# A change to a kernel

A Trainium2 kernel in raw Bass. Each change is traced through the code before it is run; then its result is given, and at the end why.

## The inputs

From the reference program:

~~~python
D_MODEL = 1024
BATCH = 1
SEQ = 256
DEPTH = 1
MIX_WIDTH = D_MODEL
CONV_WIDTH = MIX_WIDTH // 2
FFT_WIDTH = MIX_WIDTH - CONV_WIDTH
GROUP_DIM = 64
CONV_HEADS = CONV_WIDTH // GROUP_DIM
FFT_GROUPS = FFT_WIDTH // GROUP_DIM
IN_PROJ_WIDTH = 3 * CONV_WIDTH + FFT_WIDTH
CONV_K = 3
MEM_LEN = 256
XATTN_HEADS = 4
XATTN_HEAD_DIM = D_MODEL // XATTN_HEADS
N_EXPERTS = 32
TOP_K = 4
D_EXPERT = D_MODEL
SWIGLU_LIMIT = 7.0
SWIGLU_ALPHA = 1.702
ROW_BLOCK = 128
EPS = 1e-5
DEPTH_2 = 4
N_MIXERS = 3
ROPE_THETA = 500000.0
EPS_2 = 1e-6
Q_BLOCK = 128
MASK_VALUE = -1e30
A_HEADS = 8
A_HEAD_DIM = D_MODEL // A_HEADS // 2
A_V_DIM = 2 * A_HEAD_DIM
A_ROT = A_HEAD_DIM // 4
B_HEADS = 16
B_Q_RANK = 384
B_KV_RANK = 256
B_NOPE = 64
B_ROPE = 32
B_V = 64
C_GROUPS = ((128, 1), (512, 4), (2048, 16))
C_HEADS = 16
C_HEAD_DIM = 64
C_ROT = C_HEAD_DIM // 4
C_BLOCK = 64
FFN_DIM = -(-8 * D_MODEL // (3 * 256)) * 256
N_A = (DEPTH_2 + 2) // 3
N_B = (DEPTH_2 + 1) // 3
N_C = DEPTH_2 // 3
def setup_inputs(seed=0):
    out = dict(first_inputs(seed))
    for name, value in second_inputs(seed + 1).items():
        if name != "x":
            out[name + "_2"] = value
    return out
def setup_inputs(seed=0):
    import zlib
    import numpy as np
    out = dict(_drawn_inputs(seed))
    spreads = {}
    factors = {'norm_xattn': 8.0,
     'b_gate_up': 3.304,
     'b_down': 2.682,
     'final_norm_2': 2.829,
     'a_lambda_q2_2': 3.265,
     'a_subln_2': 3.262,
     'b_q_norm_2': 8.0,
     'b_kv_norm_2': 8.0}
    for name, (base, spread) in spreads.items():
        noise = np.random.default_rng([zlib.crc32(name.encode()), seed]).standard_normal(out[name].shape)
        drawn = base * np.exp(spread * noise) if base else spread * noise
        out[name] = jnp.asarray(drawn.astype(out[name].dtype))
    for name, factor in factors.items():
        out[name] = (out[name] * factor).astype(out[name].dtype)
    return out
~~~

## The kernel

This version passes the check below. Parts that the changes do not touch are left out, as marked.

~~~python
import math
import numpy as np
import concourse.bass as bass
from concourse import mybir
from contextlib import ExitStack
F32 = mybir.dt.float32
F32R = mybir.dt.float32r
I32 = mybir.dt.int32
ALU = mybir.AluOpType
ACT = mybir.ActivationFunctionType
AX = mybir.AxisListType
D = 1024
S = 256
P = 128
KB = D // P
NT = S // P
HALF = D // 2
CB = HALF // P
# ... lines 19 to 32 stand in the diff
    cols = []
    def put(name, a):
        a = np.asarray(a, np.float64).reshape(P, -1)
        CONST[name] = (sum(c.shape[1] for c in cols), a.shape[1])
        cols.append(a)
# ... lines 38 to 46 stand in the diff
    put("cs_b", rope_table(32, 0, 16))
    q, k = np.arange(S)[:, None], np.arange(S)[None, :]
    near = np.abs(q - k) <= 64
# ... lines 50 to 78 left out
CONSTS = const_table()
# ... lines 80 to 92 left out
N_PRE = 28
# ... lines 94 to 104 left out
N_POST = _at
def program(nc, x, mem, consts, dft, params, pre, post, router, bgu, bdown, wgu, wdn, out):
    ctx = ExitStack()
    with ctx:
        def sb(name, shape, dt=F32):
            return ctx.enter_context(nc.sbuf_tensor(name, shape, dt))
# ... lines 111 to 116 stand in the diff
        hid_lo = sb("hid_lo", [P, 4, S], F32R)
        w_hi = sb("w_hi", [P, SR, UW], F32R)
        w_lo = sb("w_lo", [P, SR, UW], F32R)
        ring = sb("ring", [P, R, UW])
        con = sb("con", [P, CONSTS.shape[1]])
        par = sb("par", [P, NPARAM])
        big_at = -(-nc.sbuf_base // 32) * 32
        big = sb("big", [P, 9 * 2048])
# ... lines 125 to 127 left out
        root = sb("root", [P, S])
        rstd = sb("rstd", [P, S])
        eps1 = sb("eps1", [P, 1])
# ... lines 131 to 136 stand in the diff
            return con[:, a:a + n]
        def g(name, k=0):
            return par[:, PARAM[name] + k:PARAM[name] + k + 1]
        def blocks(a, w=S):
            return a.rearrange("p (b n) -> p b n", n=w)
        def f32(a):
            return a.bitcast(F32)
        def area(at, n):
            return big[:, at * 256:(at + n) * 256]
        ones, ident = c("ones"), c("ident")
        s_x, s_mem, s_const = sem("x_loaded"), sem("mem_loaded"), sem("const_loaded")
# ... lines 148 to 156 stand in the diff
        s_osp = sem("att_out_rounded")
        s_evac = sem("tile_evacuated")
        s_xadd = sem("residual_added")
        s_sq, s_sum, s_root, s_rstd, s_norm = (sem(n) for n in ("norm_squared", "norm_summed", "norm_root", "norm_rstd", "norm_ready"))
        s_link = sem("dve_step")
        s_raw, s_rot = sem("rope_raw"), sem("rope_rotated")
        s_fpq, s_fpe, s_fy = sem("fft_seq_done"), sem("fft_seq_copied"), sem("fft_group_done")
        s_sc, s_max, s_exp, s_prob, s_tr, s_pt, s_pv, s_o = (sem("att_" + n) for n in ("scores", "max", "exp", "prob", "turned", "probt", "pv", "out"))
        s_sig = sem("ffn_sigmoid")
        s_out = sem("out_written")
# ... lines 167 to 174 left out
        POST_PH = Phase(post_in, post_hi, post_lo, post_done, N_POST)
# ... lines 176 to 180 left out
        def split_act(act, ph, u, i=0, per=0):
# ... lines 182 to 188 left out
        def split_dve(dve, ph, u, i=0, per=0):
# ... lines 190 to 194 left out
        def wait_unit(pe, ph, u, i=0, per=0):
            pe.wait_ge(ph.lo, u + 1 + i * per)
        def products(pe, out, w, x, k0, k1, start, stop, **kw):
            for k in range(k0, k1):
                (wh, wl), (xh, xl) = w(k), x(k)
                pe.matmul(out, wh, xh, start=start and k == k0, stop=False, **kw)
                pe.matmul(out, wh, xl, start=False, stop=False, **kw)
                mm = pe.matmul(out, wl, xh, start=False, stop=stop and k == k1 - 1, **kw)
            return mm
# ... lines 204 to 214 left out
        def norm_ready(eng, j, k=None):
# ... lines 216 to 268 left out
        link = Link()
# ... lines 270 to 280 left out
        def project(pe, ph, u, t, kind, src, kc=KB, i=0, per=0, tper=None):
# ... lines 282 to 285 left out
            for h in range(2):
                if kind == "T":
                    mm = products(pe, o[:, h * S:(h + 1) * S], lambda k: (wh[:, k, h * P:(h + 1) * P], wl[:, k, h * P:(h + 1) * P]), lambda k: src[k], 0, kc, True, True)
                else:
                    mm = products(pe, o[:, h * S:(h + 1) * S], lambda k: (src[k][0][:, h * P:(h + 1) * P], src[k][1][:, h * P:(h + 1) * P]), lambda k: (wh[:, k, :], wl[:, k, :]), 0, kc, True, True)
            mm.then_inc(ph.done, 1)
        def tile_done(eng, ph, u, i=0, per=0):
# ... lines 293 to 316 left out
            STAGES.append(dict(pe=pe, act=act, dve=dve, sp=sp))
        def loads(ph, dram, u0, n, width=UW):
            def run(sp):
# ... lines 320 to 327 stand in the diff
            def run(act):
                for u in range(u0, u0 + n):
                    split_act(act, ph, u + SR)
            return run
        def copy_stage(name, ph, dram, u0, kinds, src, src_ready, dests, kc=KB):
# ... lines 333 to 373 left out
        def attention(name, heads, groups, twins, q, k, v, pv_parts, o_dst, scale, ready, masks=None, coef=None, o_free=None):
# ... lines 375 to 385 left out
            W = groups * S
# ... lines 387 to 410 left out
            def turn(pe, h):
                pe.wait_ge(s_prob, base["prob"] + h + 1)
                if groups > 1 and h >= 1:
                    pe.wait_ge(s_pt, base["pt"] + h)
                if groups == 1 and h >= 2:
                    pe.wait_ge(s_pt, base["pt"] + h - 1)
                for ch in range(W // P):
                    for t in range(NT):
                        mm = pe.transpose(tbank(h, ch // 2)[:, (ch % 2) * S + t * P:(ch % 2) * S + (t + 1) * P],
                                          pr(h)[:, t, ch * P:(ch + 1) * P], ident)
                mm.then_inc(s_tr, 1)
# ... lines 422 to 494 left out
            def turned(act, h):
                act.wait_ge(s_tr, base["tr"] + h + 1)
                if h >= 1:
                    act.wait_ge(s_pv, base["pv"] + h)
                for j in range(groups):
                    ins = act.activation(probt[:, j * 512:(j + 1) * 512], tbank(h, j)[:, :], ACT.Copy)
                ins.then_inc(s_pt, 1)
# ... lines 502 to 539 left out
        def rope_stage(name, ph, dram, u0, spec, src, src_ready, rot, tabs, kc=KB, times=1, step=0):
# ... lines 541 to 771 left out
        def first_splits(ph, sp=None):
# ... lines 773 to 819 left out
        n_conv = norm_stage("conv", yc, (his[0:4], los[0:4]), ("g_conv", 0), HALF, eps1, lambda eng, k: eng.wait_ge(s_conv, 1), lambda dve: dve.wait_ge(pre_done, 16))
        n_fft = norm_stage("fft", yf, (his[4:8], los[4:8]), ("g_fft", 0), HALF, eps1, lambda eng, k: eng.wait_ge(s_fpe, CB + k + 1), none)
# ... lines 822 to 824 left out
        o_n = attention("xattn", 4, 1, 1,
# ... lines 826 to 828 left out
                        lambda n: (ht[:, 2 * n:2 * n + 2, :], hl[:, 2 * n:2 * n + 2, :]), 256 ** -0.5, lambda pe: pe.wait_ge(s_evac, t_q))
        t = resid_stage("w_o", PRE_PH, pre, PRE["w_o"], hts, lambda pe, o_n=o_n: pe.wait_ge(s_o, o_n))
# ... lines 831 to 929 stand in the diff
                for q_ in range(2):
                    for k in range(4):
                        mm = pe.transpose(bank[4 + 2 * t_ + q_][:, k * P:(k + 1) * P], hm[:, 4 * q_ + k, t_ * P:(t_ + 1) * P], ident)
                    mm.then_inc(s_ht, 1)
            pe.wait_ge(s_mc, 48)
            rw = rtr_s[:, :].rearrange("p (k n) -> p k n", n=E)
            for t_ in range(NT):
                for k in range(KB):
                    mm = pe.matmul(bank[1][:, t_ * E:(t_ + 1) * E], hm[:, k, t_ * P:(t_ + 1) * P], rw[:, k, :], start=(k == 0), stop=(k == KB - 1))
            mm.then_inc(s_lg, 1)
            pe.wait_ge(s_gt, 1)
# ... lines 941 to 1019 stand in the diff
                act.activation(h2[:, q_ // 2, (q_ % 2) * 512:(q_ % 2 + 1) * 512], bank[4 + q_][:, :], ACT.Copy).then_inc(s_h2, 1)
            act.wait_ge(s_lm, 1)
            for t_ in range(NT):
# ... lines 1023 to 1082 stand in the diff
            for t_ in range(NT):
                ins = dve.max(top8[:, t_, :], logit[:, t_, :])
            link(ins, dve)
            for t_ in range(NT):
                dve.tensor_scalar(st_[:, 4 + t_:5 + t_], top8[:, t_, 0:1], -1.0, None, ALU.mult).then_inc(s_lm, 1) if t_ else \
# ... lines 1088 to 1090 left out
            for t_ in range(NT):
                ins = dve.tensor_scalar(more[:, t_, :], logit[:, t_, :], top8[:, t_, TOP - 1:TOP], None, ALU.is_gt)
# ... lines 1093 to 1097 left out
            ins = dve.tensor_scalar(st_[:, 0:2], st_[:, 0:2], -1.0, float(TOP), ALU.mult, ALU.add)
            link(ins, dve)
            cur = 0
            for sh in (1, 2, 4, 8, 16):
                link(dve.tensor_tensor(eqs[1 - cur][:, :, 16:48], eqs[cur][:, :, 16:48], eqs[cur][:, :, 16 - sh:48 - sh], ALU.add), dve)
                cur = 1 - cur
            for t_ in range(NT):
# ... lines 1105 to 1110 stand in the diff
            link(dve.tensor_reduce(st_[:, 8:10], gates, AX.X, ALU.add), dve)
            link(dve.reciprocal(st_[:, 10:12], st_[:, 8:10]), dve)
            for t_ in range(NT):
                ins = dve.tensor_scalar(gates[:, t_, :], gates[:, t_, :], st_[:, 10 + t_:11 + t_], None, ALU.mult)
            link(ins, dve)
            dve.memset(over[:, 60:61], 0.0).then_inc(s_gt, 1)
            dve.wait_ge(s_ps, 1)
# ... lines 1118 to 1214 stand in the diff
        sl = dict(sq=sem("subln_squared"), sm=sem("subln_summed"), rt=sem("subln_root"), rd=sem("subln_ready"), nm=sem("subln_scaled"), hi=sem("subln_rounded"))
        sl_n = [0]
        for l in range(4):
            n_a = norm_stage(f"attn{l}", xts, (his, los), ("attn", 8 * l), D, eps2, src_wait, none)
            a_ready = lambda pe, n_a=n_a: norm_ready(pe, n_a)
            if l in (0, 3):
# ... lines 1221 to 1240 left out
                def sub_pe(pe, k=sl_n[0], o_n=o_n):
                    pe.wait_ge(s_o, o_n)
                    for h in range(8):
                        pe.wait_ge(sl["sq"], 8 * k + h + 1)
                        mm = pe.matmul(bank[h // 2][:, (h % 2) * S:(h % 2 + 1) * S], ones, sq[:, h, :], start=True, stop=True)
# ... lines 1246 to 1308 left out
        stage(sp=last_sp)
# ... lines 1310 to 1332 left out
def lay_out(inputs):
# ... lines 1334 to 1349 left out
    def gate_up(w, f):
        return w.reshape(KB, P, 2, f // P, P).transpose(3, 1, 0, 2, 4).reshape(f // P, P, UW)
    def rows(w):
        return w.reshape(-1, 2, P, D).transpose(0, 2, 1, 3).reshape(-1, P, UW)
# ... lines 1354 to 1374 left out
    params = np.concatenate([
        col(a["norm_mix"][0]), col(a["norm_mem"][0]), col(a["norm_xattn"][0]), col(a["norm_ffn"][0]), col(a["norm_final"]),
        col(a["g_conv_out"][0]), col(a["g_fft_out"][0]), col(a["conv_w"][0].reshape(-1)), col(a["attn_norm_2"].reshape(-1)),
        col(a["ffn_norm_2"].reshape(-1)), col(a["final_norm_2"]), col(a["b_q_norm_2"].reshape(-1)), col(a["b_kv_norm_2"].reshape(-1)),
        col(a["a_subln_2"].reshape(-1)), rep(np.concatenate([a["b_router"][0]] * 2)), rep(lam)], 1)
    return {
# ... lines 1381 to 1389 stand in the diff
    import concourse.bacc as bacc
    from concourse.bass_utils import run_bass_kernel_spmd
# ... lines 1392 to 1400 left out
~~~

## The check

Each version is built for the chip and then run in the instruction-level simulator with its race detector on. The run must end, and the outputs must be finite and agree with the reference within bounds. A version can fail by a data race, a semaphore race, a deadlock, NaN or inf, wrong values, a read of memory that it has not written, or a refusal by the build. The simulator fills memory that was never written with NaN and refuses most reads of bytes that still belong to an earlier tile.

## Change 1, to the kernel above

~~~diff
--- before.py
+++ after.py
@@ -19,14 +19,16 @@
 GROUP = 64
 E = 32
 TOP = 4
-CAP = P
-ITEMS = E + 8
+CAP = 64
+LEVELS = S // CAP
+ITEMS = E + 16
 FB = 22
 EPS1, EPS2 = 1e-5, 1e-6
 LIMIT, ALPHA = 7.0, 1.702
 R = 4
 SR = 2
 UW = 2048
+MSLOTS = 12
 MASKED = -1e30
 CONST = {}
 def const_table():
@@ -38,9 +40,10 @@
     put("ones", np.ones((P, P)))
     put("ident", np.eye(P))
     put("before", np.triu(np.ones((P, P)), 1))
-    put("slot", np.tile(np.arange(2 * P), (P, 1)))
-    put("expert", np.arange(P)[:, None])
-    put("mod32", np.arange(P)[:, None] % E == np.arange(E)[None, :])
+    put("slot", np.tile(np.arange(CAP), (P, 2)))
+    put("code", (E + np.arange(P))[:, None])
+    put("expert", (np.arange(P) % E)[:, None])
+    put("limit", (CAP * (1 + np.arange(P) // E))[:, None])
     put("rot_ac", rotation(64, 0, 8))
     put("cs_ac", rope_table(64, 0, 8))
     put("rot_b", rotation(32, 0, 16))
@@ -111,6 +114,7 @@
         def sem(name):
             return ctx.enter_context(nc.semaphore(name))
         xt = sb("xt", [P, KB, S])
+        ht_at = -(-nc.sbuf_base // 32) * 32
         ht = sb("ht_hi", [P, KB, S], F32R)
         hl = sb("ht_lo", [P, KB, S], F32R)
         hid_hi = sb("hid_hi", [P, 4, S], F32R)
@@ -131,6 +135,7 @@
         eps2 = sb("eps2", [P, 1])
         small = sb("small", [P, 64])
         items = sb("items", [1, 1 + 2 * ITEMS], I32)
+        UNIT = UW * 4
         bank = [ctx.enter_context(nc.psum_tensor(f"bank{b}", [P, 512], F32)) for b in range(8)]
         def c(name):
             a, n = CONST[name]
@@ -148,9 +153,8 @@
         s_eps = sem("eps_set")
         pre_in = [sem(f"pre_in{i}") for i in range(R)]
         pre_done, pre_hi, pre_lo = sem("pre_unit_done"), sem("pre_unit_rounded"), sem("pre_unit_split")
-        moe_in = [sem(f"moe_in{i}") for i in range(R)]
-        moe_done = sem("moe_unit_done")
-        moe_over = sem("moe_over")
+        moe_in = [sem(f"moe_in{i}") for i in range(MSLOTS)]
+        moe_used = sem("moe_unit_used")
         post_in = [sem(f"post_in{i}") for i in range(R)]
         post_done, post_hi, post_lo = sem("post_unit_done"), sem("post_unit_rounded"), sem("post_unit_split")
         s_nhi, s_nlo = sem("norm_rounded"), sem("norm_split")
@@ -320,8 +324,6 @@
                 for u in range(u0, u0 + n):
                     if u >= R:
                         sp.wait_ge(ph.lo, u - R + 1)
-                    elif ph is POST_PH and u == 0:
-                        sp.wait_ge(moe_over, 1)
                     sp.dma_start(ring[:, u % R, 0:width], dram[u, :, 0:width]).then_inc(ph.arrived[u % R], 16)
             return run
         def splits_act(ph, u0, n):
@@ -831,99 +833,71 @@
         n_ffn = norm_stage("moe", xts, [area(56 + k, 1) for k in range(KB)], ("norm_ffn", 0), D, eps1, after_tiles(t), none)
         hm = area(56, 8).rearrange("p (k n) -> p k n", n=S)
         h2 = area(0, 8).rearrange("p (t n) -> p t n", t=NT)
-        sel = area(12, 1).rearrange("p (t n) -> p t n", t=NT)
-        selw = area(13, 1).rearrange("p (t n) -> p t n", t=NT)
-        selt = area(14, 1)
-        act_rows = area(16, 4)
-        ys = area(24, 4)
-        cut = area(28, 1).rearrange("p (a n) -> p a n", a=2)
-        u1 = area(29, 1).rearrange("p (a n) -> p a n", a=2)
-        sg = area(30, 1).rearrange("p (a n) -> p a n", a=2)
-        gs = area(31, 1).rearrange("p (a n) -> p a n", a=2)
-        def parts(a, b0, n, w):
-            return a[:, b0:b0 + n, :].rearrange("p k n -> p (k n)").rearrange("p (k n) -> p k n", n=w)
-        xg_hi, xg_lo = parts(ht, 0, 4, CAP), parts(hl, 0, 4, CAP)
-        mh_hi, mh_lo = parts(hid_hi, 0, 4, CAP), parts(hid_lo, 0, 4, CAP)
-        bias_t = parts(ht, 4, 4, 2 * CAP)
-        pick = parts(hl, 4, 1, CAP)[:, 0, :]
-        gt = area(32, 1)
+        gu_s = [area(16 + b, 1) for b in range(2)]
+        hid = area(18, 2).rearrange("p (k n) -> p k n", n=CAP)
+        xg = area(20, 2).rearrange("p (k n) -> p k n", n=CAP)
+        ys = area(22, 2)
+        selt = area(24, 1)
+        sel = area(25, 1)[:, 0:NT * CAP].rearrange("p (t n) -> p t n", t=NT)
+        selw = area(26, 1).rearrange("p (t n) -> p t n", t=NT)
+        g_s, u_s, sg, gs = (area(27 + k, 1).rearrange("p (b n) -> p b n", b=2) for k in range(4))
+        gt = area(31, 1)
+        POS, GATE = 32 * 256, 33 * 256
+        pos_l, gate_l = (big[:, at:at + 256].rearrange("p (t l n) -> p t l n", t=NT, l=LEVELS) for at in (POS, GATE))
+        own_bias = big[:, 34 * 256:34 * 256 + 2 * KB]
+        over = big[:, 35 * 256:35 * 256 + 64]
+        tab = big[:, 35 * 256 + 64:35 * 256 + 65]
+        BGU = 37 * 256
+        bgu_s = big[:, BGU:BGU + E * 2 * KB]
+        rtr_s = area(39, 1)
+        bdn_s = area(52, 4)[0:E, :]
         def rt(k, w=64):
             return big[:, 40 * 256 + k * 64:40 * 256 + k * 64 + w].rearrange("p (t n) -> p t n", t=NT)
         logit, gates, more, equal, chosen, posm, tmp = (rt(k) for k in range(7))
+        NC = (LEVELS - 1) * E
+        chosen_l = big[:, 44 * 256:44 * 256 + NT * NC].rearrange("p (t l n) -> p t l n", t=NT, l=LEVELS - 1)
         top8 = big[:, 47 * 256:47 * 256 + 16].rearrange("p (t n) -> p t n", t=NT)
         st_ = big[:, 47 * 256 + 16:47 * 256 + 32]
         eqs = [big[:, 48 * 256 + k * 96:48 * 256 + k * 96 + 96].rearrange("p (t n) -> p t n", t=NT) for k in range(2)]
-        lim, alim, tab = (big[:, 50 * 256 + 56 + k:50 * 256 + 57 + k] for k in range(3))
-        over = big[:, 50 * 256:50 * 256 + 64]
-        bgu_s = area(51, 4)
-        bdn_s = area(64, 4)[0:E, :]
-        rtr_s = area(55, 1)
+        slots = [ring[:, r, :] for r in range(R)]
+        slots += [nc.alloc_sbuf_tensor_at(f"moe_w{k}", [P, UW], F32, offset=ht_at + UNIT * at)[:, :] for k, at in enumerate((3, 5, 4, 6, 0, 1, 2))]
+        slots += [area(8, 8)]
         fours = [sem(n) for n in ("moe_const", "turned_tokens", "tokens_copied", "logits", "logit_max", "logit_exp", "gate_step", "positions", "item_list", "items_ready")]
         s_mc, s_ht, s_h2, s_lg, s_lm, s_le, s_gt, s_ps, s_il, s_items = fours
-        (m_sel, m_gath, m_xhi, m_xlo, m_tsel, m_selt, m_tab, m_u1, m_cut, m_sig, m_a, m_th, m_hhi, m_hlo, m_ys, m_scat, m_add, m_gs, s_bhi, s_blo) = (
-            sem("moe_" + n) for n in ("selected", "gathered", "rows_rounded", "rows_split", "selection_turned", "selection_copied",
-                                      "table_loaded", "up_clamped", "gate_cut", "sigmoid", "activated", "hidden_turned", "hidden_rounded", "hidden_split",
-                                      "result_copied", "scattered", "added", "gate_times_sigmoid", "bias_rounded", "bias_split"))
-        moe_hi, moe_lo, moe_first = sem("moe_half_rounded"), sem("moe_half_split"), sem("moe_first_half_done")
-        s_gtp, s_gtc, s_bd = sem("gates_turned"), sem("gates_copied"), sem("down_bias_done")
+        (m_sel, m_gath, m_xg, m_bias, m_gue, m_th, m_g, m_u, m_sig, m_gs, m_h, m_ys, m_tsel, m_selt, m_scat, m_add, m_tab) = (
+            sem("moe_" + n) for n in ("selected", "gathered", "rows_copied", "own_bias", "gate_up_copied", "gate_up_turned", "gate_cut", "up_cut",
+                                      "sigmoid", "gate_times_sigmoid", "hidden", "result_copied", "selection_turned", "selection_copied",
+                                      "scattered", "added", "table_loaded"))
+        s_gtp, s_gtc, s_bd, s_bda = sem("gates_turned"), sem("gates_copied"), sem("down_bias_done"), sem("down_bias_added")
         s_big = sem("residual_after_moe")
-        PER = 12
-        HW = UW // 2
-        FREE = 2 * (R - 1)
-        MSR = SR + 1
-        more_hi, more_lo = ([nc.alloc_sbuf_tensor_at(f"{name}{f}", [P, HW], F32R, offset=big_at + 1024 * at)[:, :] for f, at in enumerate(ats)]
-                            for name, ats in (("more_hi", (8, 20)), ("more_lo", (33, 68))))
-        def half(a, l, f):
-            return a[:, l, f * HW:(f + 1) * HW]
-        def half_hi(l, f):
-            return half(w_hi, l % MSR, f) if l % MSR < SR else more_hi[f]
-        def half_lo(l, f):
-            return half(w_lo, l % MSR, f) if l % MSR < SR else more_lo[f]
-        def used_half(eng, l, f, i):
-            if l >= MSR:
-                eng.wait_ge(moe_done if f else moe_first, l - MSR + 1 + i * PER)
-        def round_half(act, l, f, i=0):
-            if f == 0:
-                act.wait_ge(moe_in[l % R], 16 * (l // R + 1) + i * (16 * PER // R))
-            used_half(act, l, f, i)
-            act.activation(half_hi(l, f), half(ring, l % R, f), ACT.Copy).then_inc(moe_hi, 1)
-        def rest_half(dve, l, f, i=0):
-            dve.wait_ge(moe_hi, 2 * l + f + 1 + i * 2 * PER)
-            dve.tensor_tensor(half_lo(l, f), half(ring, l % R, f), f32(half_hi(l, f)), ALU.subtract).then_inc(moe_lo, 1)
-        def gate_up(j):
-            return bank[(4, 5, 2, 3)[j % 4]]
-        def turned(j, n):
-            at = (j // 4 * 2 + j % 2) * P
-            return bank[6 + j // 2 % 2][:, at:at + n * P]
-        def weights(l, f, at, n):
-            return half_hi(l, f)[:, at:at + n], half_lo(l, f)[:, at:at + n]
-        def wait_half(pe, l, f, i=0):
-            pe.wait_ge(moe_lo, FREE + 2 * l + f + 1 + i * 2 * PER)
+        PER = MSLOTS
+        def free_at_start(sp, l):
+            if l < R:
+                sp.wait_ge(pre_lo, N_PRE - R + 1 + (l - N_PRE % R) % R)
+            elif l in (4, 5):
+                sp.wait_ge(pre_done, N_PRE - 1)
+            elif l < 10:
+                sp.wait_ge(pre_done, N_PRE)
         def moe_sp(sp):
-            sp.wait_ge(pre_done, N_PRE)
-            sp.dma_start(bgu_s[:, :], bgu).then_inc(s_mc, 16)
-            sp.dma_start(bdn_s[:, :], bdown).then_inc(s_mc, 16)
+            sp.wait_ge(pre_done, N_PRE - 4)
+            sp.dma_start(bgu_s, bgu).then_inc(s_mc, 16)
             sp.dma_start(rtr_s[:, :], router).then_inc(s_mc, 16)
-            def load(l, i, e):
-                src = wgu[e, l] if l < KB else wdn[e, l - KB]
-                sp.dma_start(ring[:, l % R, :], src).then_inc(moe_in[l % R], 16)
-            for l in range(PER):
-                if l < R:
-                    sp.wait_ge(pre_lo, N_PRE - R + 1 + (l - N_PRE % R) % R)
-                else:
-                    sp.wait_ge(moe_lo, FREE + 2 * (l - R + 1))
-                load(l, 0, 0)
+            for l in (10, 11, 0, 1, 2, 3, 4, 5, 6, 7, 8, 9):
+                if l == 4:
+                    sp.wait_ge(pre_done, N_PRE - 1)
+                    sp.dma_start(bdn_s[:, :], bdown).then_inc(s_mc, 16)
+                free_at_start(sp, l)
+                src = wgu[0, l] if l < KB else wdn[0, l - KB]
+                sp.dma_start(slots[l], src).then_inc(moe_in[l], 16)
             sp.wait_ge(s_items, 1)
             n = sp.value_load(items[0:1, 0:1], min_val=E, max_val=ITEMS - 1)
             with sp.Fori(1, n) as i:
-                e = sp.value_load(items[0:1, bass.ds(i + 1, 1)], min_val=0, max_val=E - 1)
+                e = sp.value_load(items[0:1, bass.ds(i + 1 + ITEMS, 1)], min_val=0, max_val=E - 1)
                 for l in range(PER):
-                    sp.wait_ge(moe_lo, FREE + 2 * (l - R + 1) + i * 2 * PER)
+                    sp.wait_ge(moe_used, i * PER + l + 1)
                     src = wgu[bass.ds(e, 1), l] if l < KB else wdn[bass.ds(e, 1), l - KB]
-                    sp.dma_start(ring[:, l % R, :], src.rearrange("a p n -> (a p) n")).then_inc(moe_in[l % R], 16)
-            for l in range(MSR):
-                sp.wait_ge(moe_lo, FREE + 2 * (l - R + 1) + n * 2 * PER)
-                load(l, 0, 0)
+                    sp.dma_start(slots[l], src.rearrange("a p n -> (a p) n")).then_inc(moe_in[l], 16)
+            sp.wait_ge(moe_used, n * PER + R)
         def moe_pe(pe):
             norm_ready(pe, n_ffn)
             for t_ in range(NT):
@@ -941,79 +915,88 @@
             pe.matmul(bank[2][:, 0:E], c("before"), chosen[:, 0, :], start=True, stop=True)
             pe.matmul(bank[2][:, E:2 * E], ones, chosen[:, 0, :], start=True, stop=False)
             pe.matmul(bank[2][:, E:2 * E], c("before"), chosen[:, 1, :], start=False, stop=True)
-            pe.matmul(bank[3][0:E, 0:2], chosen[:, 0, :], ones[:, 0:2], start=True, stop=False)
-            pe.matmul(bank[3][0:E, 0:2], chosen[:, 1, :], ones[:, 0:2], start=False, stop=True).then_inc(s_ps, 1)
+            for t_ in range(NT):
+                mm = pe.matmul(bank[3][0:NC, 0:2], chosen_l[:, t_, :, :].rearrange("p l n -> p (l n)"), ones[:, 0:2], start=(t_ == 0), stop=(t_ == 1))
+            mm.then_inc(s_ps, 1)
             pe.wait_ge(s_il, 1)
-            pe.matmul(bank[1][0:E, 0:2], c("before")[0:E, 0:E], over[0:E, 0:2], start=True, stop=True).then_inc(s_ps, 1)
+            pe.matmul(bank[1][0:NC, 0:2], c("before")[0:NC, 0:NC], over[0:NC, 0:2], start=True, stop=True).then_inc(s_ps, 1)
             pe.wait_ge(s_il, 2)
-            pe.matmul(bank[3][0:1, 0:8], c("expert")[0:E, 0:1], over[0:E, 8:16], start=True, stop=True)
-            pe.matmul(bank[1][0:1, 0:2], over[0:E, 0:1], ones[0:E, 0:2], start=True, stop=True).then_inc(s_ps, 1)
+            pe.matmul(bank[3][0:1, 0:16], c("code")[0:NC, 0:1], over[0:NC, 8:24], start=True, stop=True)
+            pe.matmul(bank[3][0:1, 16:32], c("expert")[0:NC, 0:1], over[0:NC, 8:24], start=True, stop=True)
+            pe.matmul(bank[1][0:1, 0:2], over[0:NC, 0:1], ones[0:NC, 0:2], start=True, stop=True).then_inc(s_ps, 1)
             pe.wait_ge(s_gt, 2)
             for t_ in range(NT):
                 mm = pe.transpose(bank[2][0:E, t_ * P:(t_ + 1) * P], gates[:, t_, :], ident)
             mm.then_inc(s_gtp, 1)
             pe.wait_ge(s_gtc, 1)
+            pe.wait_ge(s_h2, 4)
+            for d in range(KB):
+                mm = pe.matmul(bank[4 + d // 2][:, (d % 2) * S:(d % 2 + 1) * S], bdn_s[:, d * P:(d + 1) * P], gt[0:E, :], start=True, stop=True)
+            mm.then_inc(s_bd, 1)
+            pe.wait_ge(s_bda, 4)
             pe.wait_ge(s_items, 1)
-            pe.wait_ge(s_h2, 4)
             n = pe.value_load(items[0:1, 0:1], min_val=E, max_val=ITEMS - 1)
-            pe.wait_ge(s_blo, 1)
             def gather(value):
                 pe.wait_ge(m_sel, value)
                 for d in range(KB):
                     for t_ in range(NT):
-                        mm = pe.matmul(bank[2 + d // 4][:, (d % 4) * CAP:(d % 4 + 1) * CAP], h2[:, t_, d * P:(d + 1) * P], sel[:, t_, :], start=(t_ == 0), stop=(t_ == 1))
+                        mm = pe.matmul(bank[6][:, d * CAP:(d + 1) * CAP], h2[:, t_, d * P:(d + 1) * P], sel[:, t_, :], start=(t_ == 0), stop=(t_ == 1))
                 mm.then_inc(m_gath, 1)
-            def turn_hidden(j, i):
-                pe.wait_ge(m_a, j + 1 + i * KB)
-                if j == 2:
-                    pe.wait_ge(m_selt, i + 1)
-                if j >= 4:
-                    pe.wait_ge(m_hlo, j // 2 - 1 + i * 4)
-                mm = pe.transpose(turned(j, 1), act_rows[:, j * P:(j + 1) * P], ident)
-                if j % 2:
-                    mm.then_inc(m_th, 1)
+            def gate_up(f, i):
+                pe.wait_ge(m_gue, 4 * i + f + 1)
+                for u in (2 * f, 2 * f + 1):
+                    pe.wait_ge(moe_in[u], 16 * i + 16)
+                    w = slots[u].rearrange("p (k g n) -> p k g n", k=4, g=2)
+                    for k4 in range(4):
+                        k = 4 * (u % 2) + k4
+                        for half in range(2):
+                            mm = pe.matmul(bank[2 + f % 2][CAP * half:CAP * half + CAP, 0:S], xg[:, k, :], w[:, k4, half, :], start=(k == 0), stop=(k == KB - 1))
+                    mm.then_inc(moe_used, 1)
+            def turn(f, i):
+                pe.wait_ge(m_gue, 4 * i + f + 3)
+                pe.wait_ge(m_u, 4 * i + f + 1)
+                for c_ in range(2):
+                    mm = pe.transpose(bank[4 + f % 2][:, c_ * P:(c_ + 1) * P], gu_s[f % 2][:, c_ * P:(c_ + 1) * P], ident)
+                mm.then_inc(m_th, 1)
+            def down(m, i):
+                u = KB + m
+                pe.wait_ge(m_h, 4 * i + m + 1)
+                pe.wait_ge(moe_in[u], 16 * i + 16)
+                w = slots[u].rearrange("p (k h n) -> p k h n", k=2, h=2)
+                for k2 in range(2):
+                    for half in range(2):
+                        mm = pe.matmul(bank[7][CAP * half:CAP * half + CAP, :], hid[:, 2 * m + k2, :], w[:, k2, half, :], start=(m == 0 and k2 == 0), stop=(m == 3 and k2 == 1))
+                mm.then_inc(moe_used, 1)
             gather(1)
             with pe.Fori(0, n) as i:
+                pe.wait_ge(m_xg, i + 1)
+                gate_up(0, i)
+                pe.wait_ge(m_add, 4 * i + 4)
                 for t_ in range(NT):
-                    mm = pe.transpose(bank[7][:, t_ * P:(t_ + 1) * P], selw[:, t_, :], ident)
+                    mm = pe.transpose(bank[0][:, t_ * P:(t_ + 1) * P], selw[:, t_, :], ident)
                 mm.then_inc(m_tsel, 1)
-                pe.wait_ge(m_xlo, 2 + i * 2)
-                for j in range(KB):
-                    if j < 2:
-                        pe.wait_ge(m_add, j + 1 + i * 4)
-                    elif j >= 4:
-                        pe.wait_ge(m_gs, j - 3 + i * KB)
-                    o = gate_up(j)[:, 0:2 * CAP]
-                    r0 = 2 * E * (j // 4)
-                    pe.matmul(o, pick[r0:r0 + 2 * E, :], bias_t[r0:r0 + 2 * E, j % 4, :], start=True, stop=False)
-                    for f in range(2):
-                        wait_half(pe, j, f, i)
-                        mm = products(pe, o, lambda k: (xg_hi[:, k, :], xg_lo[:, k, :]), lambda k: weights(j, f, (k - f * (KB // 2)) * 256, 256), f * (KB // 2), (f + 1) * (KB // 2), False, f == 1)
-                        mm.then_inc(moe_done if f else moe_first, 1)
-                    if j >= 3:
-                        turn_hidden(j - 3, i)
-                pe.wait_ge(m_add, 4 + i * 4)
-                for m in range(4):
-                    pe.wait_ge(m_hlo, m + 1 + i * 4)
-                    for k2 in range(2):
-                        k = 2 * m + k2
-                        wait_half(pe, KB + m, k2, i)
-                        for hf in range(2):
-                            mm = products(pe, bank[hf][:, :], lambda k_: (mh_hi[:, k, :], mh_lo[:, k, :]), lambda k_: weights(KB + m, k2, hf * 512, 512),
-                                          k, k + 1, k == 0, k == KB - 1)
-                        mm.then_inc(moe_done if k2 else moe_first, 1)
-                    for j in ((5,), (6, 7), (), ())[m]:
-                        turn_hidden(j, i)
+                gate_up(1, i)
+                turn(0, i)
+                gate_up(2, i)
+                turn(1, i)
+                gate_up(3, i)
+                turn(2, i)
+                pe.wait_ge(m_ys, i + 1)
+                down(0, i)
+                turn(3, i)
+                for m in range(1, 4):
+                    down(m, i)
                 gather(i + 2)
-                pe.wait_ge(m_ys, i + 1)
-                for d in range(KB):
-                    mm = pe.matmul(bank[(4, 5, 0, 1)[d // 2]][:, (d % 2) * S:(d % 2 + 1) * S], ys[:, d * P:(d + 1) * P], selt, start=True, stop=True)
-                    if d % 2:
-                        mm.then_inc(m_scat, 1)
-            pe.wait_ge(s_bd, 1)
-            for d in range(KB):
-                mm = pe.matmul(bank[(2, 3, 6, 7)[d // 2]][:, (d % 2) * S:(d % 2 + 1) * S], bdn_s[:, d * P:(d + 1) * P], gt[0:E, :], start=True, stop=True)
-            mm.then_inc(moe_over, 1)
+                pe.wait_ge(m_selt, i + 1)
+                pe.wait_ge(m_u, 4 * i + 6)
+                pe.wait_ge(m_ys, i + 2)
+                for q_ in range(4):
+                    for half in range(2):
+                        d = 4 * half + q_
+                        mm = pe.matmul(bank[(0, 1, 4, 5)[2 * (q_ // 2) + half]][:, (q_ % 2) * S:(q_ % 2 + 1) * S], ys[CAP * half:CAP * half + CAP, q_ * P:(q_ + 1) * P],
+                                       selt[CAP * half:CAP * half + CAP, :], start=True, stop=True)
+                        if q_ % 2:
+                            mm.then_inc(m_scat, 1)
         def moe_act(act):
             for q_ in range(4):
                 act.wait_ge(s_ht, q_ + 1)
@@ -1023,60 +1006,47 @@
                 act.activation(gates[:, t_, :], logit[:, t_, :], ACT.Exp, bias=st_[:, 4 + t_:5 + t_]).then_inc(s_le, 1)
             act.wait_ge(s_gtp, 1)
             act.activation(gt[0:E, :], bank[2][0:E, 0:S], ACT.Copy).then_inc(s_gtc, 1)
-            act.wait_ge(s_mc, 48)
-            act.activation(bias_t, bgu_s.rearrange("p (k n) -> p k n", n=2 * CAP), ACT.Copy).then_inc(s_bhi, 1)
-            for l in range(MSR):
-                for f in range(2):
-                    round_half(act, l, f)
-            def rows_round(i):
+            def rows(i):
                 act.wait_ge(m_gath, i + 1)
-                for b_ in range(2):
-                    act.activation(xg_hi[:, 4 * b_:4 * b_ + 4, :], bank[2 + b_][:, :].rearrange("p (a n) -> p a n", n=CAP), ACT.Copy).then_inc(m_xhi, 1)
-            def sigmoid(j, i):
-                if j >= 2:
-                    act.wait_ge(m_gs, j - 1 + i * KB)
-                act.wait_ge(m_u1, j + 1 + i * KB)
-                act.activation(cut[:, j % 2, :], gate_up(j)[:, 0:CAP], ACT.Relu, bias=lim, scale=-1.0).then_inc(m_cut, 1)
-                act.wait_ge(m_cut, j + 1 + i * KB)
-                act.activation(sg[:, j % 2, :], cut[:, j % 2, :], ACT.Sigmoid, bias=alim, scale=-ALPHA).then_inc(m_sig, 1)
-            def hidden_round(p, i):
-                act.wait_ge(m_th, p + 1 + i * 4)
-                if p >= 2:
-                    act.wait_ge(m_hlo, p - 1 + i * 4)
-                act.activation(mh_hi[:, 2 * p:2 * p + 2, :], turned(2 * p, 2).rearrange("p (a n) -> p a n", a=2), ACT.Copy).then_inc(m_hhi, 1)
-            rows_round(0)
+                act.activation(xg[:, :, :], bank[6][:, :].rearrange("p (k n) -> p k n", n=CAP), ACT.Copy).then_inc(m_xg, 1)
+            def copied(f, i):
+                act.wait_ge(moe_used, i * PER + PER + 2 * f + 2)
+                act.wait_ge(m_th, 4 * i + f + 1)
+                act.activation(gu_s[f % 2], bank[2 + f % 2][:, 0:S], ACT.Copy).then_inc(m_gue, 1)
+            def sigmoid(f, i):
+                act.wait_ge(m_g, 4 * i + f + 1)
+                act.wait_ge(m_gs, 4 * i + f + 1)
+                act.activation(sg[:, f % 2, :], g_s[:, f % 2, :], ACT.Sigmoid, scale=ALPHA).then_inc(m_sig, 1)
+            rows(0)
             act.wait_ge(s_items, 1)
             n = act.value_load(items[0:1, 0:1], min_val=E, max_val=ITEMS - 1)
             with act.Fori(0, n) as i:
                 act.activation(tab, eps1[:, 0:1], ACT.Sigmoid).then_inc(m_tab, 1)
                 act.wait_ge(m_tab, i + 1)
+                copied(0, i)
                 act.wait_ge(m_tsel, i + 1)
-                act.activation(selt, bank[7][:, 0:S], ACT.Copy).then_inc(m_selt, 1)
-                for j in range(KB):
-                    for f in range(2):
-                        if j < KB - 1:
-                            round_half(act, j + MSR, f, i)
-                    if j:
-                        sigmoid(j - 1, i)
-                    if j % 2 and j >= 5:
-                        hidden_round(j // 2 - 2, i)
-                sigmoid(KB - 1, i)
-                for l in range(KB - 1, PER - 1):
-                    if l < KB + 1:
-                        hidden_round(l - KB + 3, i)
-                    for f in range(2):
-                        round_half(act, l + MSR, f, i)
-                round_half(act, PER - 1 + MSR, 0, i)
-                act.wait_ge(moe_done, PER + i * PER)
-                act.activation(ys[:, 0:512], bank[0][:, :], ACT.Copy)
-                act.activation(ys[:, 512:1024], bank[1][:, :], ACT.Copy).then_inc(m_ys, 1)
-                round_half(act, PER - 1 + MSR, 1, i)
-                rows_round(i + 1)
+                act.wait_ge(m_scat, 4 * i + 4)
+                act.activation(selt, bank[0][:, 0:S], ACT.Copy).then_inc(m_selt, 1)
+                copied(1, i)
+                sigmoid(0, i)
+                copied(2, i)
+                sigmoid(1, i)
+                copied(3, i)
+                sigmoid(2, i)
+                sigmoid(3, i)
+                act.wait_ge(moe_used, i * PER + 2 * PER)
+                act.activation(ys, bank[7][:, :], ACT.Copy).then_inc(m_ys, 1)
+                rows(i + 1)
+            act.wait_ge(moe_used, n * PER + PER)
         def moe_dve(dve):
-            dve.sem_inc(moe_lo, FREE)
-            dve.wait_ge(s_mc, 48)
-            dve.memset(lim, LIMIT)
-            dve.memset(alim, ALPHA * LIMIT)
+            dve.sem_inc(moe_used, PER)
+            dve.sem_inc(m_gue, 2)
+            dve.sem_inc(m_u, 2)
+            dve.sem_inc(m_th, 2)
+            dve.sem_inc(m_gs, 2)
+            dve.sem_inc(m_ys, 1)
+            dve.sem_inc(m_add, 4)
+            dve.sem_inc(m_scat, 4)
             dve.wait_ge(s_lg, 1)
             br = par[:, PARAM["b_router"]:PARAM["b_router"] + 64].rearrange("p (t n) -> p t n", t=NT)
             link(dve.tensor_tensor(logit, bank[1][:, 0:64].rearrange("p (t n) -> p t n", t=NT), br, ALU.add), dve)
@@ -1105,6 +1075,8 @@
                 ins = dve.scalar_tensor_tensor(tmp[:, t_, :], eqs[cur][:, t_, 16:48], st_[:, t_:t_ + 1], equal[:, t_, :], ALU.is_le, ALU.mult)
             link(ins, dve)
             link(dve.tensor_tensor(chosen, tmp, more, ALU.add), dve)
+            for l in range(LEVELS - 1):
+                dve.tensor_copy(chosen_l[:, :, l, :], chosen)
             dve.memset(over[:, 60:61], 0.0).then_inc(s_gt, 1)
             dve.wait_ge(s_le, 2)
             link(dve.tensor_tensor(gates, gates, chosen, ALU.mult), dve)
@@ -1118,97 +1090,73 @@
             link(dve.tensor_scalar(tmp, bank[2][:, 0:64].rearrange("p (t n) -> p t n", t=NT), 1.0, None, ALU.add), dve)
             link(dve.tensor_tensor(tmp, tmp, chosen, ALU.mult), dve)
             link(dve.tensor_scalar(posm, tmp, -1.0, None, ALU.add), dve)
-            dve.tensor_scalar(over[0:E, 0:2], bank[3][0:E, 0:2], float(CAP), None, ALU.is_gt).then_inc(s_il, 1)
+            for l in range(LEVELS):
+                dve.tensor_scalar(pos_l[:, :, l, :], posm, -float(CAP * l), None, ALU.add)
+                dve.tensor_copy(gate_l[:, :, l, :], gates)
+            dve.tensor_scalar(over[0:NC, 0:2], bank[3][0:NC, 0:2], c("limit")[0:NC, 0:1], None, ALU.is_gt).then_inc(s_il, 1)
             dve.wait_ge(s_ps, 2)
-            link(dve.tensor_copy(over[0:E, 4:5], bank[1][0:E, 0:1]), dve)
-            dve.tensor_scalar(over[0:E, 8:16], c("slot")[0:E, 0:8], over[0:E, 4:5], over[0:E, 0:1], ALU.is_equal, ALU.mult).then_inc(s_il, 1)
+            link(dve.tensor_copy(over[0:NC, 4:5], bank[1][0:NC, 0:1]), dve)
+            dve.tensor_scalar(over[0:NC, 8:24], c("slot")[0:NC, 0:16], over[0:NC, 4:5], over[0:NC, 0:1], ALU.is_equal, ALU.mult).then_inc(s_il, 1)
             dve.wait_ge(s_ps, 3)
             dve.tensor_scalar(items[0:1, 0:1], bank[1][0:1, 0:1], float(E), None, ALU.add)
             dve.tensor_copy(items[0:1, 1:1 + E], c("slot")[0:1, 0:E])
-            dve.tensor_copy(items[0:1, 1 + E:1 + ITEMS], bank[3][0:1, 0:8])
-            dve.memset(items[0:1, 1 + ITEMS:1 + ITEMS + E], 0)
-            link(dve.memset(items[0:1, 1 + ITEMS + E:1 + 2 * ITEMS], CAP), dve)
+            dve.tensor_copy(items[0:1, 1 + E:1 + ITEMS], bank[3][0:1, 0:16])
+            dve.tensor_copy(items[0:1, 1 + ITEMS:1 + ITEMS + E], c("slot")[0:1, 0:E])
+            link(dve.tensor_copy(items[0:1, 1 + ITEMS + E:1 + 2 * ITEMS], bank[3][0:1, 16:32]), dve)
             dve.memset(over[:, 60:61], 0.0).then_inc(s_items, 1)
-            dve.sem_inc(m_add, 4)
-            dve.wait_ge(s_bhi, 1)
-            for r0 in (E, 3 * E):
-                o = bias_t[r0:r0 + E]
-                ins = dve.tensor_tensor(o, bgu_s[r0:r0 + E].rearrange("p (k n) -> p k n", n=2 * CAP), f32(o), ALU.subtract)
-            ins.then_inc(s_blo, 1)
-            for l in range(MSR):
-                for f in range(2):
-                    rest_half(dve, l, f)
+            dve.wait_ge(s_mc, 48)
+            up_bias = bgu_s.rearrange("p (e g n) -> p e g n", e=E, g=2)[:, :, 1, :]
+            link(dve.tensor_scalar(up_bias, up_bias, 1.0, None, ALU.add), dve)
             dve.wait_ge(s_items, 1)
             n = dve.value_load(items[0:1, 0:1], min_val=E, max_val=ITEMS - 1)
             def select(i, first=False):
-                if first:
-                    e, r0 = 0, 0
-                else:
-                    e = dve.value_load(items[0:1, bass.ds(i + 1, 1)], min_val=0, max_val=E - 1)
-                    r0 = dve.value_load(items[0:1, bass.ds(i + 1 + ITEMS, 1)], min_val=0, max_val=CAP)
+                code = 0 if first else dve.value_load(items[0:1, bass.ds(i + 1, 1)], min_val=0, max_val=LEVELS * E - 1)
                 for t_ in range(NT):
-                    pc = posm[:, t_, 0:1] if first else big[:, bass.ds(40 * 256 + 5 * 64 + t_ * 32 + e, 1)]
-                    gc = gates[:, t_, 0:1] if first else big[:, bass.ds(40 * 256 + 64 + t_ * 32 + e, 1)]
-                    rows = c("slot")[:, 0:CAP] if first else con[:, bass.ds(CONST["slot"][0] + r0, CAP)]
-                    dve.tensor_scalar(sel[:, t_, :], rows, pc, None, ALU.is_equal)
-                    dve.tensor_scalar(selw[:, t_, :], rows, pc, gc, ALU.is_equal, ALU.mult)
-                mc = c("mod32")[:, 0:1] if first else con[:, bass.ds(CONST["mod32"][0] + e, 1)]
-                dve.tensor_scalar(pick, ones, mc, None, ALU.mult).then_inc(m_sel, 1)
+                    pc = big[:, POS + t_ * P:POS + t_ * P + 1] if first else big[:, bass.ds(POS + t_ * P + code, 1)]
+                    gc = big[:, GATE + t_ * P:GATE + t_ * P + 1] if first else big[:, bass.ds(GATE + t_ * P + code, 1)]
+                    dve.tensor_scalar(sel[:, t_, :], c("slot")[:, 0:CAP], pc, None, ALU.is_equal)
+                    ins = dve.tensor_scalar(selw[:, t_, :], c("slot"), pc, gc, ALU.is_equal, ALU.mult)
+                ins.then_inc(m_sel, 1)
             select(0, True)
-            def rows_rest(i):
-                for b_ in range(2):
-                    dve.wait_ge(m_xhi, 1 + b_ + i * 2)
-                    o = xg_hi[:, 4 * b_:4 * b_ + 4, :]
-                    dve.tensor_tensor(xg_lo[:, 4 * b_:4 * b_ + 4, :], bank[2 + b_][:, :].rearrange("p (a n) -> p a n", n=CAP), f32(o), ALU.subtract).then_inc(m_xlo, 1)
-            def hidden_rest(p, i):
-                dve.wait_ge(m_hhi, p + 1 + i * 4)
-                dve.tensor_tensor(mh_lo[:, 2 * p:2 * p + 2, :], turned(2 * p, 2).rearrange("p (a n) -> p a n", a=2), f32(mh_hi[:, 2 * p:2 * p + 2, :]), ALU.subtract).then_inc(m_hlo, 1)
-            def activate(j, i):
-                dve.wait_ge(m_gs, j + 1 + i * KB)
-                dve.scalar_tensor_tensor(act_rows[:, j * P:(j + 1) * P], u1[:, j % 2, :], 1.0, gs[:, j % 2, :], ALU.add, ALU.mult).then_inc(m_a, 1)
-            def gate_times_sigmoid(j, i):
-                dve.wait_ge(m_sig, j + 1 + i * KB)
-                dve.scalar_tensor_tensor(gs[:, j % 2, :], gate_up(j)[:, 0:CAP], LIMIT, sg[:, j % 2, :], ALU.min, ALU.mult).then_inc(m_gs, 1)
-            rows_rest(0)
-            with dve.Fori(0, n) as i:
-                for j in range(KB):
-                    if j < KB - 1:
-                        rest_half(dve, j + MSR, 0, i)
-                    if j >= 2:
-                        activate(j - 2, i)
-                    if j >= 6:
-                        hidden_rest(j - 6, i)
-                    if j < KB - 1:
-                        rest_half(dve, j + MSR, 1, i)
-                    if j:
-                        gate_times_sigmoid(j - 1, i)
-                    if j >= 2:
-                        dve.wait_ge(m_a, j - 1 + i * KB)
-                    dve.wait_ge(moe_done, j + 1 + i * PER)
-                    dve.tensor_scalar(u1[:, j % 2, :], gate_up(j)[:, CAP:2 * CAP], LIMIT, -LIMIT, ALU.min, ALU.max).then_inc(m_u1, 1)
-                activate(KB - 2, i)
-                gate_times_sigmoid(KB - 1, i)
-                activate(KB - 1, i)
-                for l in range(KB - 1, PER):
-                    if l < KB + 1:
-                        hidden_rest(l - KB + 3, i)
-                    for f in range(2):
-                        rest_half(dve, l + MSR, f, i)
-                    if l == KB:
-                        dve.wait_ge(m_tsel, i + 1)
-                        select(i + 1)
-                rows_rest(i + 1)
-                for b_ in range(4):
-                    dve.wait_ge(m_scat, b_ + 1 + i * 4)
-                    o = xt[:, 2 * b_:2 * b_ + 2, :]
-                    dve.tensor_tensor(o, o, bank[(4, 5, 0, 1)[b_]][:, :].rearrange("p (a n) -> p a n", a=2), ALU.add).then_inc(m_add, 1)
-            dve.memset(over[:, 60:61], 0.0).then_inc(s_bd, 1)
-            dve.wait_ge(moe_over, 1)
+            dve.wait_ge(s_bd, 1)
             for b_ in range(4):
                 o = xt[:, 2 * b_:2 * b_ + 2, :]
-                dve.tensor_tensor(o, o, bank[(2, 3, 6, 7)[b_]][:, :].rearrange("p (a n) -> p a n", a=2), ALU.add).then_inc(s_big, 1)
+                dve.tensor_tensor(o, o, bank[4 + b_][:, :].rearrange("p (a n) -> p a n", a=2), ALU.add).then_inc(s_bda, 1)
+            def activate(f, i):
+                dve.wait_ge(m_th, 4 * i + f + 3)
+                for c_ in range(2):
+                    ins = dve.tensor_scalar(g_s[:, f % 2, c_ * CAP:(c_ + 1) * CAP], bank[4 + f % 2][:, c_ * P:c_ * P + CAP], own_bias[:, 2 * f + c_:2 * f + c_ + 1], LIMIT, ALU.add, ALU.min)
+                ins.then_inc(m_g, 1)
+                for c_ in range(2):
+                    ins = dve.tensor_scalar(u_s[:, f % 2, c_ * CAP:(c_ + 1) * CAP], bank[4 + f % 2][:, c_ * P + CAP:(c_ + 1) * P], own_bias[:, KB + 2 * f + c_:KB + 2 * f + c_ + 1],
+                                            LIMIT + 1.0, ALU.add, ALU.min)
+                ins.then_inc(m_u, 1)
+                dve.wait_ge(m_sig, 4 * i + f + 1)
+                dve.tensor_tensor(gs[:, f % 2, :], g_s[:, f % 2, :], sg[:, f % 2, :], ALU.mult).then_inc(m_gs, 1)
+                dve.wait_ge(m_u, 4 * i + f + 3)
+                dve.wait_ge(m_gs, 4 * i + f + 3)
+                dve.wait_ge(m_ys, i + 1)
+                dve.scalar_tensor_tensor(hid[:, 2 * f:2 * f + 2, :].rearrange("p k n -> p (k n)"), u_s[:, f % 2, :], 1.0 - LIMIT, gs[:, f % 2, :], ALU.max, ALU.mult).then_inc(m_h, 1)
+            with dve.Fori(0, n) as i:
+                e = dve.value_load(items[0:1, bass.ds(i + 1 + ITEMS, 1)], min_val=0, max_val=E - 1)
+                dve.tensor_copy(own_bias, big[:, bass.ds(BGU + e * (2 * KB), 2 * KB)]).then_inc(m_bias, 1)
+                dve.wait_ge(m_bias, i + 1)
+                activate(0, i)
+                activate(1, i)
+                dve.wait_ge(m_gath, i + 1)
+                dve.wait_ge(m_tsel, i + 1)
+                select(i + 1)
+                activate(2, i)
+                activate(3, i)
+                for b_ in range(4):
+                    dve.wait_ge(m_scat, 4 * i + b_ + 5)
+                    p_ = (0, 2, 1, 3)[b_]
+                    o = xt[:, 2 * p_:2 * p_ + 2, :]
+                    dve.tensor_tensor(o, o, bank[(0, 1, 4, 5)[b_]][:, :].rearrange("p (a n) -> p a n", a=2), ALU.add).then_inc(m_add, 1)
+            dve.wait_ge(m_add, 4 * n + 4)
+            dve.memset(over[:, 60:61], 0.0).then_inc(s_big, 1)
         stage(pe=moe_pe, act=moe_act, dve=moe_dve, sp=moe_sp)
-        moe_stage = lambda eng, k: eng.wait_ge(s_big, k // 2 + 1)
+        moe_stage = lambda eng, k: eng.wait_ge(s_big, 1)
         first_splits(POST_PH)
         n_fin = norm_stage("first_final", xts, xts, ("norm_final", 0), D, eps1, moe_stage, none)
         src_wait = lambda eng, k: norm_ready(eng, n_fin, k)
@@ -1381,9 +1329,9 @@
         "xin": channels(a["x"][0]), "memin": channels(a["mem"][0]), "consts": CONSTS, "dft": DFT, "params": params,
         "pre": np.stack(pre), "post": np.stack(post),
         "router": a["w_router"][0].reshape(KB, P, E).transpose(1, 0, 2).reshape(P, -1),
-        "bgu": a["b_gate_up"][0].reshape(E, 2, 2, 4, P).transpose(2, 0, 3, 1, 4).reshape(2, 1, E, D).repeat(2, 1).reshape(P, D),
+        "bgu": a["b_gate_up"][0].reshape(E, 2, KB, P).transpose(3, 0, 1, 2).reshape(P, E * 2 * KB),
         "bdown": a["b_down"][0],
-        "wgu": a["w_gate_up"][0].reshape(E, KB, P, 2, KB, P).transpose(0, 4, 2, 1, 3, 5).reshape(E, KB, P, UW),
+        "wgu": a["w_gate_up"][0].reshape(E, 2, 4, P, 2, 4, 2 * P).transpose(0, 5, 1, 3, 2, 4, 6).reshape(E, KB, P, UW),
         "wdn": a["w_down"][0].reshape(E, 4, 2, P, D).transpose(0, 1, 3, 2, 4).reshape(E, 4, P, UW),
     }
 def kernel(**inputs):
~~~

### Trace

1. Hunks in order.
- Constants: `CAP = 64`, `LEVELS = 4`, `ITEMS = 48`, `MSLOTS = 12`. Tables: `slot` becomes arange(64) twice, `code`, `expert` and `limit` are new or changed, `mod32` goes.
- `ht_at` and `UNIT` (8192 bytes) are added. `moe_in` grows to 12 semaphores; `moe_used` replaces `moe_done` and `moe_over`.
- `loads` loses the `moe_over` wait.
- The MoE block gets a new map of `big`, new slots, and new SP, PE, ACT and DVE streams.
- `moe_stage` waits for `s_big` 1. `bgu` and `wgu` get new layouts.

2. Slot bytes. From `ht_at`, `ht` is unit 0, `hl` unit 1, the two 4096-byte `hid` tensors unit 2, `w_hi` units 3 and 4, `w_lo` 5 and 6, and `ring` 7 to 10. The offsets `(3, 5, 4, 6, 0, 1, 2)` make slots 4 to 10 `w_hi[0]`, `w_lo[0]`, `w_hi[1]`, `w_lo[1]`, `ht`, `hl` and `hid`. Slot 11 is areas 8 to 15 of `big`, beside `h2` in 0 to 7. The slots do not overlap. The remaining areas (16–39, 40, 41, 44, 47, 48, 52–55, 56–63) are disjoint too.

3. Are the first loads early? Slot l below 4 waits for `pre_lo` 25+l, so unit 24+l has been split. Slots 4 and 5 wait for `pre_done` 27, so unit 26, the last in half 0 of `w_hi`/`w_lo`, is consumed. Slots 6 to 9 wait for 28. Slots 10 and 11, `bgu_s` (areas 37, 38) and `rtr_s` (39) wait only for `N_PRE - 4` = 24. If `w_o` is the last four units, attention may still be running then. Which areas attention uses is in lines left out, so this stays an unresolved risk and not a finding.

4. Slot counts. `moe_used` starts at 12 through `dve.sem_inc(moe_used, PER)`. PE consumes units 0 to 7 and then 8 to 11, one increment each. SP at i=1, l=0 waits for 13, which is unit 0 of item 0. At i=n-1, l=11 it waits for 12n, the end of item n-2. `moe_in[u]` is awaited at 16, 32, up to 16n, and gets one DMA per item. SP's last wait, `n * PER + R`, means ring slots 0 to 3 of the last item are free, so it replaces the removed post wait. ACT ends at `n * PER + PER`, before the post phase rounds into `w_hi`; DVE's low halves follow those rounds.

5. Can the starting increments race? `moe_used`, `m_gue`, `m_th`, `m_ys` and `m_scat` get DVE increments first and PE or ACT increments later. Those engines reach theirs only past `m_sel` or `s_items`, which DVE raises later in its own queue. Closed.

6. Item list. `chosen_l` has 96 columns, row p being level 1+p//32 of expert p%32. `limit` gives 64, 128, 192; `code` = 32+p is the index level*32+expert. There are 1024 choices, and k extra levels of an expert need at least 64k+1 tokens, so at most 15 extras occur: n is at most 47 = `ITEMS-1`. `over[0:NC, 8:24]` holds 16 ranks. Select of item n reads `items` at most at index 48, still a code; unused codes come from zero sums and are 0. `items` has 97 columns. The largest code is 127, as bounded.

7. Selection. `pos_l` for one t_ is 128 columns, matching `POS + t_ * P + code`. An unchosen token is -1-64l and matches no slot. `chosen_l`, `pos_l` and `gate_l` are followed by later DVE instructions carrying `s_gt` and `s_il`; the Trainium skill calls the VectorE queue strict FIFO. Later semaphore round trips also lie between their writes and `select`. `sel` and `selw` are overwritten after `m_gath` i+1 and `m_tsel` i+1. Item 1's select in trip 0 gives `m_sel` 2, awaited by `gather(2)`. No stale read is found.

8. Weights. `wgu` reshapes D as (2, 4, P) and columns as (2, 4, 256); its transpose gives unit 2f+khalf and, per partition, (k4, gate/up, 256). `gate_up` reads `k = 4 * (u % 2) + k4` and `w[:, k4, half, :]`, agreeing. `bgu` gives column e*16+g*8+k, matching `own_bias` 2f+c_ and `KB` + 2f+c_. The up bias is raised by 1, then clipped to at most 8 and at least -6: the old clamp of ±7 plus one. The gate is `min` 7 and `Sigmoid` uses scale 1.702. `wdn` is unchanged and splits as (k2, half, 512).

9. Banks with two partition halves. Gate goes to partitions 0–63 and up to 64–127 of bank 2 or 3, each with its own `start`. Would one clear the other's bits? The Trainium skill's PSUM page limits the clear to the quadrants written, so the interleaved groups are independent. The same holds for bank 7 in `down`.

10. Scatter with K=64. `ys` and `selt` start together at partition 0 or 64, giving two row tiles. The PSUM page warns that different row tiles must not write one bank at once. Banks are `(0, 1, 4, 5)[2 * (q_ // 2) + half]`: half 0 has 0 and 4, half 1 has 1 and 5, so they are apart. Increments arrive in the order 0, 1, 4, 5 with d pairs 0/1, 4/5, 2/3, 6/7; `p_ = (0, 2, 1, 3)` fits.

11. Bank reuse. Trip 0: `gate_up(0)` needs `m_gue` 1, preset to 2; f=2 needs 3, which is `copied(0)`. `turn(2)` needs `m_u` 3, activation 0 done. Trip i: `m_add` 4i+4 means every previous sum has left banks 0, 1, 4 and 5. Scatter waits `m_u` 4i+6 for f=3's reads of bank 5, `m_selt` for bank 0, and `m_ys` i+2. Bank 6 is rewritten after `m_xg` i+1, bank 7 after `m_ys` i+1. Before the loop, `s_bda` 4 clears banks 4 to 7; `s_gtc` and `s_items` clear 2 and 3.

12. SBUF reuse. `gu_s[f%2]` waits `m_th` 4i+f+1, turn f-2. `sg` waits the matching `m_gs`. `hid` waits `m_ys` i+1, all previous down products. `u_s` and `gs` at f=2 follow the DVE wait for `m_gs` of f=1, an instruction after f=0's hidden product. `selt` waits `m_scat` 4i+4. `ys` comes later on ACT, so it has the same cover. `xg` is rewritten after `moe_used` 12i+24.

13. Deadlock. PE does g0, turns `selw`, g1, t0, g2, t1, g3, t2, d0, t3. ACT does copy 0, `selt`, copy 1, sigmoid 0, copy 2, sigmoid 1, copy 3. Sigmoid 0 needs t0, which needs copy 0; copy 2 needs g2; t2 needs copy 2; d0 needs hidden 0; d2 needs activation 2, after a select whose waits are already met. No cycle appears. The last DVE wait is 4n+4, exactly what is produced.

14. Build. K=96 products start at partition 0, the column tile of 64 starts at 64, operands are F32 on both sides, and GpSimd is absent. `put("slot")` shrinks the constants and the slots alias existing space. Semaphores rise by about two.

15. Weighing. No printed line fails. The riskiest new access is the set of loads after `pre_done` 24, whose earlier owners are in lines left out. The riskiest visible one, scatter into shared banks, is closed by the `m_u` 4i+6 and `m_ys` waits and by separate banks per row tile. The forecast is a pass, with a race at those early loads as the main alternative.

Verdict before the run: it passes the check (chance of passing: 77 in 100).

### Result

The version passed the check. It also gave the right result on a Trainium2 chip.

## Why change 1 passed

A near version deadlocked:

~~~text
DeadlockException: Deadlock detected!
simulate(): machine quiescent with 36 timeline(s) still parked — deadlock:
  core 0 I-11953: parked on SemWait { wait: SyncWait { sync_type: semaphore, id: 192, ant_name: Some("residual_after_moe"), wait_mode: sem_ge_imm, wait_value: Some(2), wait_reg: None }, receive_overhead_ns: 8 }
  core 0 I-14484: parked on SemWait { wait: SyncWait { sync_type: semaphore, id: 138, ant_name: Some("norm_root"), wait_mode: sem_ge_imm, wait_value: Some(7), wait_reg: None }, receive_overhead_ns: 7 }
[cut]
~~~

From that version to this one:

~~~diff
--- before.py
+++ after.py
@@ -1157,5 +1157,5 @@
             dve.memset(over[:, 60:61], 0.0).then_inc(s_big, 1)
         stage(pe=moe_pe, act=moe_act, dve=moe_dve, sp=moe_sp)
-        moe_stage = lambda eng, k: eng.wait_ge(s_big, k // 2 + 1)
+        moe_stage = lambda eng, k: eng.wait_ge(s_big, 1)
         first_splits(POST_PH)
         n_fin = norm_stage("first_final", xts, xts, ("norm_final", 0), D, eps1, moe_stage, none)
~~~

The handover out of the expert phase could most easily have broken. In the passing version the phase sends one signal, `dve.memset(over[:, 60:61], 0.0).then_inc(s_big, 1)`, and the norm's readiness function is `eng.wait_ge(s_big, 1)` for every block.

The near version kept `eng.wait_ge(s_big, k // 2 + 1)`. For k = 0 and 1 that asks for 1, but for k = 2 it asks for 2, and for k = 7 it asks for 4. Only one increment is printed, so the first demand for 2 cannot be met. The message names exactly that: I-11953 parked on `residual_after_moe`, `wait_value: Some(2)`. I-14484, parked on `norm_root` at 7, is likely downstream, since the norm cannot go on.

One signal is enough for the data as well. `m_add` starts at 4 and each of n items adds 4, so `dve.wait_ge(m_add, 4 * n + 4)` passes only after every residual add has completed. The memset follows it on the same engine.

The rule comes from the code and the message: a threshold must not exceed the increments that its semaphore gets in all. The run also gave the right result on the chip.

The trace in hindsight. The forecast was right. Step 13 came closest to the deciding place, finding 4n+4 "exactly what is produced", which makes the single `s_big` signal late enough. The trace did not carry this to the consumer: `s_big` 1 stands only in step 1, with no recount of the per-block demand against one increment.

Step 11 is false where it says "`m_u` 3, activation 0 done": with 2 preset, the third `m_u` increment comes right after the `u_s` writes, before `m_h`. It proves the reads of bank 4 finished, which is what `turn(2)` needs.

Step 3 rested on left-out attention lines; this run showed no race at those early loads.

To carry over. When a change merges several completion signals into one, recount every consumer's threshold, especially those computed from a block index, and check that the single signal follows all the writes it stands for.
